# A change to a kernel

A Trainium2 kernel in raw Bass. Each change is traced through the code before it is run; then its result is given, and at the end why.

## The inputs

From the reference program:

~~~python
D_MODEL = 1024
BATCH = 1
SEQ = 256
DEPTH = 2
HEAD_DIM = 64
EPS = 1e-6
SWA_Q_HEADS = 8
SWA_KV_HEADS = 2
SWA_GROUP = SWA_Q_HEADS // SWA_KV_HEADS
WINDOW = 128
BLOCK = 128
SWA_WIDTH = SWA_Q_HEADS * HEAD_DIM
KV_WIDTH = SWA_KV_HEADS * HEAD_DIM
SSM_WIDTH = D_MODEL // 2
SSM_GROUP_CH = 16
SSM_GROUPS = SSM_WIDTH // SSM_GROUP_CH
SSM_STATE = 64
DT_MIN = 0.001
DT_MAX = 0.1
EVEN_IN = SWA_WIDTH + 2 * KV_WIDTH + SSM_WIDTH
EVEN_MIX = SWA_WIDTH + SSM_WIDTH
SB_HEADS = D_MODEL // HEAD_DIM
SB_WIDTH = SB_HEADS * HEAD_DIM
SB_BLOCK = 128
D_FF = -(-8 * D_MODEL // (3 * 256)) * 256
N_EVEN = (DEPTH + 1) // 2
N_ODD = DEPTH // 2
DEPTH_2 = 1
GLA_HEADS = 4
GLA_DK = 64
GLA_DV = 128
GLA_LOWRANK = 16
GLA_TAU = 16.0
GLA_CHUNK = 64
MOBA_HEADS = 8
MOBA_DH = 64
MOBA_BLOCK = 256
MOBA_TOPK = 3
MOBA_QCHUNK = 128
REL_BUCKETS = 32
REL_MAX_DIST = 128
MEM_LEN = 256
MEM_HEADS = 4
MEM_DH = 128
N_GROUPS = 4
EXPERTS_PER_GROUP = 8
N_EXPERTS = N_GROUPS * EXPERTS_PER_GROUP
def setup_inputs(seed=0):
    out = dict(first_inputs(seed))
    for name, value in second_inputs(seed + 1).items():
        if name != "x":
            out[name + "_2"] = value
    return out
def setup_inputs(seed=0):
    import zlib
    import numpy as np
    out = dict(_drawn_inputs(seed))
    spreads = {}
    factors = {'even_norm': 3.682,
     'q_norm': 5.761,
     'k_norm': 8.0,
     'sinks': 4.31,
     'ssm_a_re': 56.502,
     'ssm_c_im': 2.692,
     'ssm_b_glu': 8.0,
     'odd_norm': 2.729,
     'g_mem_2': 8.0,
     'g_mix_2': 3.109,
     'b_alpha_2': 3.601,
     'g_gla_head_2': 3.69,
     'g_cross_2': 8.0,
     'b_router_group_2': 28.896,
     'b_router_expert_2': 57.288,
     'g_final_2': 8.057,
     'g_moe_2': 8.0,
     'w_router_group_2': 2.77,
     'w_router_expert_2': 2.835}
    for name, (base, spread) in spreads.items():
        noise = np.random.default_rng([zlib.crc32(name.encode()), seed]).standard_normal(out[name].shape)
        drawn = base * np.exp(spread * noise) if base else spread * noise
        out[name] = __import__('jax').numpy.asarray(drawn.astype(out[name].dtype))
    for name, factor in factors.items():
        out[name] = (out[name] * factor).astype(out[name].dtype)
    return out
~~~

## The kernel

This version passes the check below. Parts that the changes do not touch are left out, as marked.

~~~python
from contextlib import ExitStack
import math
import numpy as np
import concourse.bass as bass
from concourse import mybir
F32 = mybir.dt.float32
F32R = mybir.dt.float32r
I32 = mybir.dt.int32
U32 = mybir.dt.uint32
ALU = mybir.AluOpType
ACT = mybir.ActivationFunctionType
AX = mybir.AxisListType
P = 128
T = 256
D = 1024
KT = D // P
EPS = 1e-6
NEG = -1.0e30
# ... lines 19 to 25 left out
GLA_HEADS, GLA_CHUNK, GLA_TAU = 4, 64, 16.0
MOBA_HEADS = 8
MEM_HEADS = 4
N_GROUPS, PER_GROUP, N_EXPERTS, D_EXPERT = 4, 8, 32, 512
# ... lines 30 to 32 left out
RING = 6
# ... lines 34 to 36 left out
FFN_UNITS = D_FF // UNIT
LOOP_UNITS = 4
LOOP_PIECES = 3 * LOOP_UNITS
SLOTS = 32
TEAM = P // SLOTS
# ... lines 42 to 51 left out
FIRST_PIECE = {}
# ... lines 53 to 72 left out
TILE_PLAN = ([("cols", ["v"]), ("norm0", VA * 2), ("u", ["a"] * 2), ("ssm_c", ["v"] * 2), ("ssm_w", ["a"] * 8),
# ... lines 74 to 81 left out
                ("g_kT", ["v"]), ("g_att", ["v"] * 2), ("g_kv", ["v"] * 2), ("g_o", ["a"] * 2)]
             + [("moba_s", ["v"] * 8), ("z", ["v"] * 4), ("moba_pt", VA * 4), ("moba_o", ["v"] * 2),
                ("g_oT", ["v"] * 2), ("z", ["v"] * 2), ("proj_g", ["v"] * 4), ("proj_m", ["v"] * 4),
                ("norm5", ["v"] * 4), ("mem_k", VA), ("norm6", ["v"] * 4), ("c_q", VA),
                ("c_s", ["v"] * 4), ("mem_v", VA), ("c_pt", VA * 2), ("c_o", ["v"] * 2), ("norm7", VA * 2),
                ("router", ["v"]), ("rank", ["v"])])
TILE_NO, TILE_WHO, TILE_COUNT = {}, [], {}
for _name, _who in TILE_PLAN:
    for _w in _who:
        _i = TILE_COUNT.get(_name, 0)
        TILE_NO[(_name, _i)] = len(TILE_WHO)
        TILE_COUNT[_name] = _i + 1
        TILE_WHO.append(_w)
ROW_NORM = {0: 0, 1: 8, 2: 16, 3: 24, 4: 32, 6: 40, 7: 48, 5: 56}
ROW_LOADS, MISC_LOADS = 17, 9
# ... lines 97 to 103 stand in the diff
RESIDUALS_BEFORE = {1: 1, 2: 2, 3: 3, 4: 4, 6: 5, 7: 6, 8: 7}
def bucket_ranges():
# ... lines 106 to 113 left out
        self.engine, self.sem, self.count = engine, sem, 0
    def mark(self, instruction):
        self.count += 1
        instruction.then_inc(self.sem, 1)
        return self.count
    def done(self, instruction):
        self.engine.wait_ge(self.sem, self.mark(instruction))
def build(nc, a, out):
    with ExitStack() as ctx:
        def sb(name, shape, dt=F32):
            return ctx.enter_context(nc.sbuf_tensor(name, shape, dt))
# ... lines 125 to 128 left out
        def sem(name):
            return ctx.enter_context(nc.semaphore(name))
        ring_byte = next_byte()
        ring = sb("ring", [P, SLABS, PIECE])
        X = sb("X", [P, 2, D])
        XN = sb("XN", [P, 2, D])
        HT_byte = next_byte()
        HT = sb("HT", [P, KT, T])
# ... lines 137 to 145 left out
        iota8 = sb("iota8", [P, 8])
        sinks = sb("sinks_b", [P, 16])
        router_b = sb("router_b", [P, 36])
        router_w = sb("router_w", [P, KT, 36])
# ... lines 150 to 152 left out
        moe_gain = cols[:, ROW_MOE:ROW_MOE + KT]
        bias_row = fixed[0:8, 1920:2304]
        spare_slab, gfin = sb("spare_slab", [P, PIECE]), sb("final_gain", [P, D])[:, :]
        ms = sb("ms", [P, 36])
# ... lines 157 to 232 left out
        mGT, mS, mSW, mSWT = at(0, KT, P), at(1024, 2, P), at(1280, 2, P), at(1536, T)
        mHT, mY = at(1792, 4, P), at(2816, D)
        mE, mG, mH = at(3840, 2 * UNIT), at(5200, 2 * UNIT), at(5712, 2 * UNIT)
        mRK, mAS = at(4608, 2, N_EXPERTS), at(4672, 2, N_EXPERTS)
        earlier, ones, slot_no = at(4736, P), at(4864, P), at(4992, TEAM, SLOTS)
        need = at(5120, 16)
        rounds_i = need[:, 15:16].bitcast(I32)
        rt = at(6224, 256)
# ... lines 241 to 243 left out
        ps = ctx.enter_context(nc.psum_tensor("ps", [P, 8, 512], F32))
# ... lines 245 to 250 left out
        rows_loaded, ssm_loaded, misc_loaded = sem("rows_loaded"), sem("ssm_loaded"), sem("misc_loaded")
# ... lines 252 to 257 left out
        bank_full = sem("bank_full")
        emptied = {"v": sem("vector_emptied"), "a": sem("scalar_emptied")}
        mean_sq, normed = sem("mean_square_ready"), sem("normed_ready")
# ... lines 261 to 288 left out
        s_y_read = sem("ssm_outputs_read")
        gla_st, gla_out = sem("gla_states_ready"), sem("gla_out_ready")
# ... lines 291 to 297 stand in the diff
        m_gathered, m_gt = sem("gathered_full"), {"v": sem("gathered_by_vector"), "a": sem("gathered_by_scalar")}
        m_turned, m_swt = sem("choosers_turned"), sem("choosers_ready")
# ... lines 300 to 303 left out
        m_out_full, m_added = sem("scattered_full"), [sem("scattered_added_0"), sem("scattered_added_1")]
        fin = sem("final_ready")
        v_order, a_order, g_order = sem("vector_order"), sem("scalar_order"), sem("gpsimd_order")
        def full_count(name, i):
            return TILE_NO[(name, i)] + 1
# ... lines 309 to 313 left out
        def open_tile(pe, name, i):
            n = TILE_NO[(name, i)]
            if n >= 4:
                pe.wait_ge(emptied[TILE_WHO[n - 4]], TILE_WHO[:n - 3].count(TILE_WHO[n - 4]))
            return bank(name, i)
        def full_tile(eng, name, i):
            eng.wait_ge(bank_full, full_count(name, i))
            return bank(name, i)
        def wait_emptied(eng, name, i):
            who, n = emptied_count(name, i)
            eng.wait_ge(emptied[who], n)
# ... lines 325 to 349 left out
        def _(sp):
            def load(k, src, t=0, it=None):
                if k >= RING:
                    need = k - RING + 1
# ... lines 354 to 369 left out
            def ffn(name, layer):
                base = FIRST_PIECE[name]
# ... lines 372 to 388 left out
            def moe():
# ... lines 390 to 392 left out
                def put(g, k, src):
                    base = FIRST_PIECE["moe"]
                    team0, team1 = (isinstance(g, int) and g == i for i in range(2))
                    slot = k if team0 and k < SLABS else (k + SLABS - EXTRA) % SLABS
                    if team0 and SLABS <= k < SLABS + EXTRA:
                        n = k - SLABS
                        if n == 1:
                            sp.wait_ge(bank_full, full_count("g_oT", 1))
                        elif n in (2, 3):
                            sp.wait_ge(normed, 12)
                        elif n in (4, 5):
                            sp.wait_ge(piece_used, FIRST_PIECE["mem_v"] + 2)
                        elif n == 6:
                            sp.wait_ge(bank_full, full_count("c_o", 1))
                        elif n == 7:
                            sp.wait_ge(piece_used, base)
                        elif n == 8:
                            sp.wait_ge(bank_full, full_count("router", 0))
                        sp.dma_start(spare[n].rearrange("p (k c) -> p k c", k=src.shape[1]), src)\
                            .then_inc(spare_loaded[n], 16)
                        return
                    if team0 and k < SLABS:
                        if EXPERT_FREE[k] is not None:
                            sp.wait_ge(piece_used, EXPERT_FREE[k])
                    elif team0:
                        sp.wait_ge(piece_used, base + k - SLABS - EXTRA + 1)
                    elif team1 and k < EXTRA:
                        sp.wait_ge(piece_used, base + k + TEAM_PIECES - SLABS - EXTRA + 1)
                    else:
                        sp.wait_ge(piece_used, g * TEAM_PIECES + (base + k - SLABS + 1))
                    dst = ring[:, EXPERT_SLAB[slot], :].rearrange("p (k c) -> p k c", k=src.shape[1])
                    sp.dma_start(dst, src).then_inc(expert_loaded[slot], 16)
                def rows_half(w, it, e, half):
                    return w[bass.ds(it * (TEAM * D) + e * D, D), :]\
# ... lines 427 to 452 left out
            for tb in range(2):
                sp.dma_start(X[:, tb, :], a["x"][0, tb * P:(tb + 1) * P, :]).then_inc(x_loaded[tb], 16)
# ... lines 455 to 459 left out
            for r, v in row_loads:
                n = v.shape[0] // P
                sp.dma_start(rows[r:r + n, :], v.rearrange("(r c) -> r c", c=P)).then_inc(rows_loaded, 16)
            group("u", w0, 768, 2)
            group("kv", w0, 512, 1)
# ... lines 465 to 474 stand in the diff
            group_half("glu", a["ssm_w_glu"][0])
            group_rows("even_out_b", a["even_w_out"][0][512:1024], 2)
            group_rows("even_out_a", a["even_w_out"][0][0:512], 2)
            ffn("ffn0", 0)
            for half in range(2):
                for i, name in enumerate(("odd_q", "odd_k", "odd_v")):
# ... lines 481 to 495 left out
            for tb in range(2):
                sp.wait_ge(fin, tb + 1)
                sp.dma_start(out[0, tb * P:(tb + 1) * P, :], XN[:, tb, :]).then_inc(out_stored, 16)
            sp.wait_ge(out_stored, 32)
        @block.gpsimd
        def _(pool):
# ... lines 502 to 542 left out
            pool.nop().then_inc(s_dec, 1)
            pool.wait_ge(misc_loaded, 16 * MISC_LOADS)
# ... lines 545 to 547 left out
            pool.dma_start(bias_dram, bias_row[:, :].unsqueeze(1).to_broadcast([8, P, 384])).then_inc(bias_stored, 16)
# ... lines 549 to 559 left out
            pool.nop().then_inc(swa_qn, 1)
            pool.dma_start(moe_gain, a["g_moe_2"][0].rearrange("(p k) -> p k", k=KT)).then_inc(moe_gain_loaded, 16)
            pool.wait_ge(bias_stored, 16)
            pool.wait_ge(mean_sq, 10)
            pool.dma_start(BT, bass.AP(bias_dram.tensor, offset=P - 1, ap=[[383, P], [P * 384, 8], [1, T]]))\
                .then_inc(bias_loaded, 16)
            pool.dma_start(g_gain, a["g_gla_head_2"][0].rearrange("h v -> (h v)").partition_broadcast(P))\
# ... lines 567 to 578 stand in the diff
        def _(act):
# ... lines 580 to 586 left out
            def norm_sq(n, src):
                for tb in range(2):
                    if n == 0:
                        act.wait_ge(x_loaded[tb], 16)
                    elif n == 5:
                        act.wait_ge(mem_loaded, 16)
                    else:
                        act.wait_ge(residual, 4 * RESIDUALS_BEFORE[n] - 2 + 2 * tb)
                    act.activation(XN[:, tb, :], src[:, tb, :], ACT.Square, scale=1.0 / 32,
                                   accum_out=ms[:, 2 * n + tb:2 * n + tb + 1]).then_inc(mean_sq, 1)
            def norm_columns(n, dst=HT):
                for i in (1, 3):
                    b = full_tile(act, f"norm{n}", i)
                    for kk in range(2):
                        kt = 2 * i + kk
                        ins = act.activation(dst[:, kt, :], b[:, kk * T:(kk + 1) * T], ACT.Copy,
                                             scale=cols[:, ROW_NORM[n] + kt:ROW_NORM[n] + kt + 1])
                    ins.then_inc(emptied["a"], 1)
# ... lines 605 to 612 left out
            def softmax_exp(name, S, heads, spans, scale=1.0):
                act.wait_ge(scored, ATT[name] + 1)
                for k, (c0, c1) in enumerate(spans):
                    for h in range(heads):
                        i = k * heads + h
                        ins = act.activation(S[:, h, c0:c1], S[:, h, c0:c1], ACT.Exp, bias=sm[:, 16 + i:17 + i],
                                             scale=scale, accum_out=sm[:, 32 + i:33 + i])
# ... lines 620 to 623 left out
            def norm_columns_split(n, hi=HT_hi):
                for i in range(4):
                    b = full_tile(act, f"norm{n}", i)
                    for kk in range(2):
                        kt = 2 * i + kk
                        ins = act.activation(hi[:, kt, :], b[:, kk * T:(kk + 1) * T], ACT.Copy,
                                             scale=cols[:, ROW_NORM[n] + kt:ROW_NORM[n] + kt + 1])
                    ins.then_inc(ht_hi, 1)
            def piece_hi_part(name, n, it=None):
                k = FIRST_PIECE[name] + n
                h = SPLIT_NO[k]
                turn = 16 * (k // RING + 1)
# ... lines 636 to 640 left out
            def glu(layer):
                base = layer * FFN_UNITS
# ... lines 643 to 888 left out
            def merged_hi(i):
                act.wait_ge(summed, i + 1)
                act.activation(HT_hi[:, 2 * i:2 * i + 2, :], HT[:, 2 * i:2 * i + 2, :], ACT.Copy).then_inc(summed_hi, 1)
# ... lines 892 to 903 left out
            norm_sq(6, X)
# ... lines 905 to 911 left out
            softmax_exp("c", S3, 4, ((0, T), (T, 2 * T)), scale=float(P) ** -0.5).then_inc(expd, 1)
            empty("mem_v", 1, c_v[:, :, 256:512], 2)
            pt_odd("c", PT3, 512, 4)
# ... lines 915 to 933 stand in the diff
            def first(g):
                gathered(g)
                turned(g)
            def team(g, it, look):
                act.wait_ge(m_gate, g + 1)
                act.activation(mE, ps[:, 2, :], ACT.Sigmoid).then_inc(m_sig, 1)
                act.wait_ge(m_h_turned, g + 1)
                act.activation(mHT, ps[:, 7, :].rearrange("p (a b) -> p a b", a=4), ACT.Copy).then_inc(m_ht, 1)
                act.wait_ge(m_y_full, g + 1)
                act.activation(mY[:, 0:512], ps[:, 4, :], ACT.Copy).then_inc(m_y["a"], 1)
# ... lines 944 to 950 left out
        def _(pe):
            def piece(k, n, it=None):
                turn = 16 * (k // RING + 1)
                pe.wait_ge(loaded[k % RING], turn if it is None else it * 16 + turn)
                return ring[:, k % RING, :].rearrange("p (k c) -> p k c", k=n)
            def norm(n, wait=True):
                banks = [open_tile(pe, f"norm{n}", i) for i in range(4)]
                fillers = FILLERS.get(n, (0, 0))
                for _ in range(fillers[0]):
                    pe.transpose(banks[0][:, 0:P], ident[:, :], ident[:, :])
                raw = n in RAW_NORMS or n == 7
                order = [(tb, kt) for tb in range(2) for kt in range(KT)]
                if raw:
                    order = [(tb, 2 * i + kk) for i in range(4) for tb in range(2) for kk in range(2)]
                for tb, kt in order:
                    if raw and kt % 4 == 0:
                        pe.wait_ge(residual, 4 * RESIDUALS_BEFORE[n] - 3 + 2 * tb + kt // 4)
                    elif not raw and kt == 0:
                        pe.wait_ge(normed, 2 * n + tb + 1)
                    c = (kt % 2) * T + tb * P
                    ins = pe.transpose(banks[kt // 2][:, c:c + P], (X if raw else XN)[:, tb, kt * P:(kt + 1) * P], ident[:, :])
                    if tb == kt % 2 == 1:
                        ins.then_inc(bank_full, 1)
                for _ in range(fillers[1]):
                    pe.transpose(ps[:, 4, 0:P], ident[:, :], ident[:, :])
                if wait:
                    wait_all_emptied(pe, f"norm{n}")
# ... lines 978 to 1343 left out
            for odd in range(2):
                b = open_tile(pe, "g_o", odd)
                for tb, hp in ((tb, hp) for tb in range(2) for hp in range(2)):
# ... lines 1347 to 1349 left out
                    for e in range(2):
                        n = 2 * tb + e
                        if n:
                            ins = pe.matmul(b[64 * e:64 * e + 64, c:c + P],
                                            g_x[3][hh:hh + 64, hp, 64 * n:64 * n + 64],
                                            g_st[hh:hh + 64, hp, n - 1, :], start=False, stop=True,
                                            skip_group_check=True)
# ... lines 1357 to 1399 left out
            for t in range(2):
                b = open_tile(pe, "c_o", t)
# ... lines 1402 to 1406 left out
                                        PT3[:, h, kb * T:(kb + 1) * T], start=(kb == 0), stop=(kb == 1))
                ins.then_inc(bank_full, 1)
# ... lines 1409 to 1424 stand in the diff
            pe.matmul(b[:, 32:64], ones, mAS[:, 0, :], start=True, stop=False)
# ... lines 1426 to 1446 stand in the diff
                def take(n):
                    nonlocal k
                    team0 = isinstance(g, int) and g == 0
# ... lines 1450 to 1459 left out
                def pay(ins):
                    nonlocal owed
                    if owed:
                        ins.then_inc(piece_used, TEAM)
# ... lines 1464 to 1469 stand in the diff
                            for e in range(TEAM):
                                own = slice(e * SLOTS, (e + 1) * SLOTS)
                                ins = pe.matmul(ps[own, 2 + up, :], mGT[:, kt, own], w[e][:, k4, :],
                                                start=(kt == 0), stop=(kt == KT - 1))
# ... lines 1474 to 1479 stand in the diff
                    for half in range(2):
                        for f in range(2):
                            ins = pe.transpose(ps[:, 7, (2 * half + f) * P:(2 * half + f + 1) * P],
                                               mH[:, half * UNIT + f:(half + 1) * UNIT:2], ident[:, :])
                    ins.then_inc(m_h_turned, 1)
                def down(half):
                    w = [take(2) for e in range(TEAM)]
                    for f in range(2):
                        for c in range(2):
                            for e in range(TEAM):
                                own = slice(e * SLOTS, (e + 1) * SLOTS)
                                ins = pe.matmul(ps[own, 4 + c, :], mHT[:, 2 * half + f, own],
                                                w[e][:, f, c * 512:(c + 1) * 512], start=(half == f == 0),
# ... lines 1493 to 1500 stand in the diff
                gate_or_up(1)
                pe.wait_ge(m_up, g + 1)
                pe.nop().then_inc(piece_used, TEAM)
                turn_hidden()
                pe.wait_ge(m_added[1], g + 1)
                pe.wait_ge(m_ht, g + 1)
                down(0)
# ... lines 1508 to 1514 stand in the diff
                for tb in range(2):
                    for half in range(2):
                        ins = pe.matmul(ps[:, 2 + 2 * tb + half, :], mSWT[:, tb * P:(tb + 1) * P],
                                        mY[:, half * 512:(half + 1) * 512], start=True, stop=True)
                        pay(ins)
                    ins.then_inc(m_out_full, 1)
                if look:
# ... lines 1522 to 1528 stand in the diff
            o = Order(ve, v_order)
            def rsqrt(m, y):
                t = sm[:, 120:120 + m.shape[1]]
                o.done(ve.tensor_scalar(m, m, EPS, None, ALU.add))
                o.done(ve.tensor_scalar(y.bitcast(I32), m.bitcast(I32), -0.5, float(0x5F3759DF), ALU.mult, ALU.add))
# ... lines 1534 to 1536 left out
                    o.done(ve.scalar_tensor_tensor(y, t, 1.5, y, ALU.add, ALU.mult))
            def norm(n, src):
# ... lines 1539 to 1544 stand in the diff
                    return
                for tb in range(2):
                    ve.tensor_scalar(XN[:, tb, :], src[:, tb, :], y[:, tb:tb + 1], None, ALU.mult).then_inc(normed, 1)
            def keep_roots(n):
                ve.wait_ge(root_full, RAW_NORMS.index(n) + 1)
                o.done(ve.tensor_copy(roots[n][1], ps[:, 4, 0:T]))
            def norm_columns(n, dst=HT):
                for i in (0, 2):
                    b = full_tile(ve, f"norm{n}", i)
# ... lines 1554 to 1557 left out
                    ins.then_inc(emptied["v"], 1)
            def empty(name, i, dst, rearr=None, scale=None, n=512):
# ... lines 1560 to 1562 left out
                if scale is None:
                    ve.tensor_copy(dst, b).then_inc(emptied["v"], 1)
                else:
                    ve.tensor_scalar(dst, b, scale, None, ALU.mult).then_inc(emptied["v"], 1)
            def out_lo_part(name, i, first, lo):
                b = full_tile(ve, name, i).rearrange("p (a b) -> p a b", a=2)
                ve.wait_ge(out_hi, 2 * SPLIT_TILES.index(name) + i + 1)
                ve.tensor_tensor(lo, b, MT_hi[:, first:first + 2, :].bitcast(F32), ALU.subtract).then_inc(emptied["v"], 1)
# ... lines 1571 to 1637 left out
                    def step(ins, c):
                        ins.then_inc(glu_step, 1)
                        ve.wait_ge(glu_step, nth(2, c))
# ... lines 1641 to 2128 left out
            maxima(S3, 4, spans, scale=float(P) ** -0.5)
# ... lines 2130 to 2132 left out
            pt_even("c", PT3, 512, 4)
            piece_lo_part("c_out", 1)
# ... lines 2135 to 2222 stand in the diff
                    ve.wait_ge(m_turned, g + 1)
                    choose(g + 1, it + 1)
                gate, up = ps[:, 2, :], ps[:, 3, :]
# ... lines 2226 to 2229 left out
                ve.tensor_tensor(mH, mG, up, ALU.mult).then_inc(m_hid, 1)
                ve.wait_ge(m_y_full, g + 1)
                ve.tensor_copy(mY[:, 512:1024], ps[:, 5, :]).then_inc(m_y["v"], 1)
                if look:
                    gathered(g + 1)
                for tb in range(2):
                    ve.wait_ge(m_out_full, g * 2 + (tb + 1))
                    ve.wait_ge(m_added[tb], g + 1)
                    for half in range(2):
                        xs = X[:, tb, half * 512:(half + 1) * 512]
                        ins = ve.tensor_tensor(xs, xs, ps[:, 2 + 2 * tb + half, :], ALU.add)
                    ins.then_inc(m_added[tb], 1)
                if not look:
# ... lines 2243 to 2251 stand in the diff
            ve.wait_ge(gfin_loaded, 16)
            norm(8, X)
            for tb in range(2):
                ve.wait_ge(normed, 18)
                ve.tensor_tensor(XN[:, tb, :], XN[:, tb, :], gfin, ALU.mult).then_inc(fin, 1)
_INS = ["x", "even_norm", "even_w_in", "q_norm", "k_norm", "sinks", "ssm_a_re", "ssm_a_im", "ssm_b_re", "ssm_b_im",
# ... lines 2258 to 2260 left out
        "g_cross_2", "w_cq_2", "w_ckv_2", "w_co_2", "g_moe_2", "w_router_group_2", "b_router_group_2",
        "w_router_expert_2", "b_router_expert_2", "w_exp_gate_2", "w_exp_up_2", "w_exp_down_2", "g_final_2"]
# ... lines 2263 to 2277 left out
~~~

## The check

Each version is built for the chip and then run in the instruction-level simulator with its race detector on. The run must end, and the outputs must be finite and agree with the reference within bounds. A version can fail by a data race, a semaphore race, a deadlock, NaN or inf, wrong values, a read of memory that it has not written, or a refusal by the build. The simulator fills memory that was never written with NaN and refuses most reads of bytes that still belong to an earlier tile.

## Change 1, to the kernel above

~~~diff
--- before.py
+++ after.py
@@ -97,7 +97,7 @@
 RESIDUAL_NO = {"even_out": 0, "ffn0": 1, "odd_out": 2, "ffn1": 3, "mix_out": 4, "c_out": 5, "moe": 6}
 ROW_D, ROW_BGLU, ROW_BALPHA, ROW_QN, ROW_KN, ROW_ARE, ROW_AIM, ROWS = 64, 68, 72, 74, 75, 76, 92, 108
 ROW_MOE, COLS = ROWS, ROWS + KT
-ROUTE_FILLERS = 60, 28
+ROUTE_FILLERS = 22, 6
 GLU_FILLERS = 56
 FILLERS = {}
 RAW_NORMS = (1, 2, 3, 4)
@@ -291,7 +291,7 @@
         out_hi = sem("attention_out_hi_made")
         summed, summed_hi, merged = sem("branches_summed"), sem("merged_hi_made"), sem("merged_ready")
         r_sig = sem("gla_r_sigmoid")
-        rt_arg, rt_exp, rt_w = sem("router_args"), sem("router_exp"), sem("route_w_ready")
+        rt_root, rt_arg, rt_exp, rt_w = sem("router_roots"), sem("router_args"), sem("router_exp"), sem("route_w_ready")
         moe_consts, ranked = sem("moe_constants"), sem("ranks_and_rounds_ready")
         m_step, m_sel, m_round = sem("moe_vector_step"), sem("slots_chosen"), sem("ranks_lowered")
         m_pick = sem("plain_choosers_made")
@@ -465,10 +465,10 @@
             group("q", w0, 0, 2)
             sp.dma_start(sinks[:, 0:8], a["sinks"][0].partition_broadcast(P)).then_inc(misc_loaded, 16)
             sp.dma_start(sinks[:, 8:16], a["sinks"][0].partition_broadcast(P)).then_inc(misc_loaded, 16)
-            sp.dma_start(router_b[:, 0:4], a["b_router_group_2"][0].partition_broadcast(P)).then_inc(misc_loaded, 16)
-            sp.dma_start(router_b[:, 4:36], a["b_router_expert_2"][0].partition_broadcast(P)).then_inc(misc_loaded, 16)
-            sp.dma_start(router_w[:, :, 0:4], a["w_router_group_2"][0].rearrange("(k p) n -> p k n", p=P)).then_inc(misc_loaded, 16)
-            sp.dma_start(router_w[:, :, 4:36], a["w_router_expert_2"][0].rearrange("(k p) n -> p k n", p=P)).then_inc(misc_loaded, 16)
+            sp.dma_start(router_b[:, 32:36], a["b_router_group_2"][0].partition_broadcast(P)).then_inc(misc_loaded, 16)
+            sp.dma_start(router_b[:, 0:32], a["b_router_expert_2"][0].partition_broadcast(P)).then_inc(misc_loaded, 16)
+            sp.dma_start(router_w[:, :, 32:36], a["w_router_group_2"][0].rearrange("(k p) n -> p k n", p=P)).then_inc(misc_loaded, 16)
+            sp.dma_start(router_w[:, :, 0:32], a["w_router_expert_2"][0].rearrange("(k p) n -> p k n", p=P)).then_inc(misc_loaded, 16)
             sp.dma_start(alr_w[:, :, :], a["w_in_2"][0].rearrange("(k p) n -> p k n", p=P)[:, :, OFF_ALR:OFF_ALR + 16]).then_inc(misc_loaded, 16)
             sp.dma_start(alpha_w[:, :], a["w_alpha_up_2"][0]).then_inc(misc_loaded, 16)
             sp.dma_start(relT[:, :], a["rel_bias_2"].rearrange("b h -> h b"), allow_slow_non_contiguous=True).then_inc(misc_loaded, 16)
@@ -567,12 +567,12 @@
                 .then_inc(gain_loaded, 16)
             pool.wait_ge(bank_full, full_count("g_oT", 1))
             pool.dma_start(mem_raw, a["mem_2"][0].rearrange("(b p) d -> p b d", p=P)).then_inc(mem_loaded, 16)
-            pool.wait_ge(normed, 16)
+            pool.wait_ge(bank_full, full_count("c_o", 1))
             o.mark(pool.memset(ones, 1.0))
             o.done(pool.memset(earlier, 1.0))
             pool.affine_select(out=earlier, in_=earlier, compare_op=ALU.is_gt, fill=0.0, base=0,
                                pattern=[[1, P]], channel_multiplier=-1)
-            pool.iota(slot_no, [[0, TEAM], [1, SLOTS]], base=0, channel_multiplier=0,
+            pool.iota(slot_no, [[0, TEAM], [1, SLOTS]], base=1, channel_multiplier=0,
                       allow_small_or_imprecise_dtypes=True).then_inc(moe_consts, 1)
             pool.dma_start(gfin, a["g_final_2"].partition_broadcast(P)).then_inc(gfin_loaded, 16)
         @block.scalar
@@ -915,19 +915,26 @@
             piece_hi_part("c_out", 1)
             for i in range(2):
                 out_hi_part("c_o", i, 2 * i)
+            norm_sq(7, X)
             norm_columns(7)
-            norm_sq(7, X)
+            act.wait_ge(rt_root, 1)
             for tb in range(2):
-                act.wait_ge(rt_arg, tb + 1)
+                act.activation(XN[:, tb, :].rearrange("p (k c) -> p c k", k=KT),
+                               X[:, tb, :].rearrange("p (c k) -> p c k", k=KT), ACT.Copy,
+                               scale=ms[:, 32 + tb:33 + tb]).then_inc(normed, 1)
+            act.wait_ge(rt_arg, 1)
+            for tb in range(2):
                 q = rt[:, 128 * tb:128 * tb + 128]
-                act.activation(q[:, 60:64], q[:, 0:4], ACT.Exp, bias=q[:, 64:65], accum_out=q[:, 65:66])
-                act.activation(q[:, 66:67], q[:, 67:68], ACT.Exp).then_inc(rt_exp, 1)
+                act.activation(q[:, 88:92], q[:, 32:36], ACT.Exp, bias=q[:, 93:94], accum_out=q[:, 92:93])
+                act.activation(q[:, 94:95], q[:, 120:121], ACT.Exp).then_inc(rt_exp, 1)
             def gathered(g):
-                act.wait_ge(m_gathered, g + 1)
-                for kt in range(4):
-                    ins = act.activation(mGT[:, kt, :], ps[:, 0, kt * P:(kt + 1) * P], ACT.Copy,
-                                         scale=moe_gain[:, kt:kt + 1])
-                ins.then_inc(m_gt["a"], 1)
+                for half in range(2):
+                    act.wait_ge(m_gathered, g * 2 + (half + 1))
+                    for k4 in range(2):
+                        kt = 4 * half + k4
+                        ins = act.activation(mGT[:, kt, :], ps[:, half, k4 * P:(k4 + 1) * P], ACT.Copy,
+                                             scale=moe_gain[:, kt:kt + 1])
+                    ins.then_inc(m_gt["a"], 1)
             def turned(g):
                 act.wait_ge(m_turned, g + 1)
                 act.activation(mSWT, ps[:, 6, 0:T], ACT.Copy).then_inc(m_swt, 1)
@@ -1409,16 +1416,18 @@
             wait_all_emptied(pe, "c_o")
             output_part_split("c_out", range(2), 0, 0, 1, MT_hi, lambda kt: c_lo[:, kt, :])
             output_done("c_out")
-            norm(7)
+            norm(7, wait=False)
             b = open_tile(pe, "router", 0)
-            for tb in range(2):
-                for kt in range(KT):
+            for kt in range(KT):
+                if kt % 2 == 0:
+                    wait_emptied(pe, "norm7", kt // 2)
+                for tb in range(2):
                     ins = pe.matmul(b[:, tb * 64:tb * 64 + 36], HT[:, kt, tb * P:(tb + 1) * P], router_w[:, kt, :],
-                                    start=(kt == 0), stop=(kt == KT - 1))
+                                    start=(kt == 0), stop=(kt == KT - 1), skip_group_check=True)
             ins.then_inc(bank_full, 1)
             for _ in range(ROUTE_FILLERS[0]):
                 pe.transpose(ps[:, 4, 0:P], ident[:, :], ident[:, :])
-            pe.wait_ge(rt_w, 2)
+            pe.wait_ge(rt_w, 1)
             pe.wait_ge(moe_consts, 1)
             b = open_tile(pe, "rank", 0)
             pe.matmul(b[:, 0:32], earlier, mAS[:, 0, :], start=True, stop=True)
@@ -1426,21 +1435,27 @@
             pe.matmul(b[:, 32:64], earlier, mAS[:, 1, :], start=False, stop=True)
             pe.matmul(b[:, 64:96], ones, mAS[:, 0, :], start=True, stop=False)
             pe.matmul(b[:, 64:96], ones, mAS[:, 1, :], start=False, stop=True).then_inc(bank_full, 1)
-            def gather(g, pay=lambda ins: None):
+            def gather(g, halves, pay=lambda ins: None):
+                pe.wait_ge(m_pick, g * 2 + 2)
+                for half in halves:
+                    for k4 in range(4):
+                        kt = 4 * half + k4
+                        for tb in range(2):
+                            ins = pe.matmul(ps[:, half, k4 * P:(k4 + 1) * P], XN[:, tb, kt * P:(kt + 1) * P],
+                                            mS[:, tb, :], start=(tb == 0), stop=(tb == 1))
+                            pay(ins)
+                    ins.then_inc(m_gathered, 1)
+            def turn(g):
                 pe.wait_ge(m_sel, g + 1)
-                for kt in range(KT):
-                    for tb in range(2):
-                        ins = pe.matmul(ps[:, kt // 4, (kt % 4) * P:(kt % 4 + 1) * P], XN[:, tb, kt::KT],
-                                        mS[:, tb, :], start=(tb == 0), stop=(tb == 1))
-                        pay(ins)
-                ins.then_inc(m_gathered, 1)
-            def turn(g):
                 for tb in range(2):
                     ins = pe.transpose(ps[:, 6, tb * P:(tb + 1) * P], mSW[:, tb, :], ident[:, :])
                 ins.then_inc(m_turned, 1)
             def first(g):
-                gather(g)
-                turn(g)
+                if isinstance(g, int):
+                    gather(g, (0,))
+                else:
+                    gather(g, (0, 1))
+                    turn(g)
             def team(g, it, look):
                 k = 0
                 owed = False
@@ -1464,6 +1479,9 @@
                     owed = False
                 def gate_or_up(up):
                     for half in range(2):
+                        if not up:
+                            pe.wait_ge(m_gt["a"], g * 2 + (half + 1))
+                            pe.wait_ge(m_gt["v"], g * 2 + (half + 1))
                         w = [take(KT // 2) for e in range(TEAM)]
                         for k4 in range(KT // 2):
                             kt = KT // 2 * half + k4
@@ -1474,6 +1492,9 @@
                                 pay(ins)
                         if half == 0:
                             ins.then_inc(piece_used, TEAM)
+                        if half == up == 0 and isinstance(g, int) and g == 0:
+                            gather(g, (1,))
+                            turn(g)
                     ins.then_inc(m_up if up else m_gate, 1)
                 def turn_hidden():
                     pe.wait_ge(m_hid, g + 1)
@@ -1493,8 +1514,6 @@
                                                 stop=(half == f == 1))
                                 pay(ins)
                     ins.then_inc(m_y_full if half else piece_used, 1 if half else TEAM)
-                pe.wait_ge(m_gt["a"], g + 1)
-                pe.wait_ge(m_gt["v"], g + 1)
                 pe.wait_ge(m_added[0], g + 1)
                 gate_or_up(0)
                 owed = True
@@ -1508,7 +1527,7 @@
                 down(1)
                 owed = True
                 if look:
-                    gather(g + 1, pay)
+                    gather(g + 1, (0, 1), pay)
                 pe.wait_ge(m_swt, g + 1)
                 pe.wait_ge(m_y["a"], g + 1)
                 pe.wait_ge(m_y["v"], g + 1)
@@ -1522,7 +1541,7 @@
                     turn(g + 1)
             for _ in range(ROUTE_FILLERS[1]):
                 pe.transpose(ps[:, 4, 0:P], ident[:, :], ident[:, :])
-            pe.wait_ge(ranked, 1)
+            pe.wait_ge(normed, 16)
             over_teams(pe, first, team, peel=True)
         @block.vector
         def _(ve):
@@ -1539,6 +1558,9 @@
                 y = ms[:, 18 + 2 * n:20 + 2 * n]
                 ve.wait_ge(mean_sq, 2 * n + 2)
                 rsqrt(ms[:, 2 * n:2 * n + 2], y)
+                if n == 7:
+                    ve.nop().then_inc(rt_root, 1)
+                    return
                 if n in RAW_NORMS:
                     ve.nop().then_inc(normed, 2)
                     ve.tensor_copy(roots[n][0], y.unsqueeze(2).to_broadcast([P, 2, P])).then_inc(root_rows, 1)
@@ -2135,88 +2157,91 @@
             for i in range(2):
                 out_lo_part("c_o", i, 2 * i, c_lo[:, 2 * i:2 * i + 2, :])
             add_residual(5)
+            route = rt.rearrange("p (b c) -> p b c", b=2)
+            o.mark(ve.memset(route[:, :, 36:40], NEG))
             norm_columns(7)
             norm(7, X)
             rb = full_tile(ve, "router", 0)
-            qs = [rt[:, 128 * tb:128 * tb + 128] for tb in range(2)]
-            def both(*steps):
-                for step in steps:
-                    for q in qs:
-                        o.mark(step(q))
+            block_of = lambda c0, c1: [rt[:, 128 * tb + c0:128 * tb + c1] for tb in range(2)]
+            numbers = lambda c0, c1: route[:, :, c0:c1].bitcast(U32)
+            def best8(c0, values, found):
+                for v, m in zip(block_of(*values), block_of(c0, c0 + 8)):
+                    o.mark(ve.max(m, v))
                 ve.wait_ge(v_order, o.count)
-            idx = lambda q: q[:, 76:84].bitcast(U32)
-            for tb, q in enumerate(qs):
-                o.mark(ve.memset(q[:, 4:8], NEG))
-                y = ms[:, 32 + tb:33 + tb]
-                o.mark(ve.scalar_tensor_tensor(q[:, 0:4], rb[:, 64 * tb:64 * tb + 4], y, router_b[:, 0:4], ALU.mult, ALU.add))
-                o.mark(ve.scalar_tensor_tensor(q[:, 8:40], rb[:, 64 * tb + 4:64 * tb + 36], y, router_b[:, 4:36],
-                                               ALU.mult, ALU.add))
+                for v, m, i in zip(block_of(*values), block_of(c0, c0 + 8), block_of(found, found + 8)):
+                    o.mark(ve.max_index(i.bitcast(U32), m, v))
+                ve.wait_ge(v_order, o.count)
+            logits = route[:, :, 0:32].rearrange("p b (g e) -> p b g e", g=N_GROUPS)
+            in_group, group_is = route[:, :, 96:104], route[:, :, 56:60]
+            for tb in range(2):
+                o.mark(ve.scalar_tensor_tensor(rt[:, 128 * tb:128 * tb + 36], rb[:, 64 * tb:64 * tb + 36],
+                                               ms[:, 32 + tb:33 + tb], router_b[:, :], ALU.mult, ALU.add))
             ve.wait_ge(v_order, o.count)
             ve.nop().then_inc(emptied["v"], 1)
-            both(lambda q: ve.max(q[:, 68:76], q[:, 0:8]))
-            both(lambda q: ve.max_index(idx(q), q[:, 68:76], q[:, 0:8]))
-            both(lambda q: ve.tensor_scalar(q[:, 64:65], q[:, 68:69], -1.0, None, ALU.mult),
-                 lambda q: ve.tensor_copy(q[:, 84:85], idx(q)[:, 0:1]))
-            both(lambda q: ve.tensor_scalar(q[:, 48:52], iota8[:, 0:4], q[:, 84:85], None, ALU.is_equal))
-            both(lambda q: ve.tensor_scalar(q[:, 40:48], q[:, 8:16], q[:, 48:49], None, ALU.mult))
-            for g in range(1, N_GROUPS):
-                both(lambda q: ve.scalar_tensor_tensor(q[:, 40:48], q[:, 8 + 8 * g:16 + 8 * g], q[:, 48 + g:49 + g],
-                                                       q[:, 40:48], ALU.mult, ALU.add))
-            both(lambda q: ve.max(q[:, 68:76], q[:, 40:48]))
-            both(lambda q: ve.max_index(idx(q), q[:, 68:76], q[:, 40:48]))
-            for q in qs:
-                ve.tensor_tensor(q[:, 67:68], q[:, 69:70], q[:, 68:69], ALU.subtract).then_inc(rt_arg, 1)
-            both(lambda q: ve.tensor_copy(q[:, 84:86], idx(q)[:, 0:2]))
-            both(lambda q: ve.tensor_scalar(q[:, 16:24], iota8[:, :], q[:, 84:85], None, ALU.is_equal),
-                 lambda q: ve.tensor_scalar(q[:, 24:32], iota8[:, :], q[:, 85:86], None, ALU.is_equal))
-            both(lambda q: ve.tensor_tensor(q[:, 16:24], q[:, 16:24], q[:, 24:32], ALU.add))
-            for tb, q in enumerate(qs):
-                for g in range(N_GROUPS):
-                    ins = ve.tensor_scalar(mAS[:, tb, 8 * g:8 * g + 8], q[:, 16:24], q[:, 48 + g:49 + g], None, ALU.mult)
-                ins.then_inc(rt_w, 1)
+            best8(40, (32, 40), 48)
+            o.done(ve.tensor_copy(route[:, :, 60:61], numbers(48, 49)))
+            o.done(ve.tensor_tensor(group_is, iota8[:, 0:4].unsqueeze(1).to_broadcast([P, 2, 4]),
+                                    route[:, :, 60:61].to_broadcast([P, 2, 4]), ALU.is_equal))
+            by_expert = route[:, :, 64:96].rearrange("p b (e g) -> p b e g", g=N_GROUPS)
+            o.done(ve.tensor_tensor(by_expert, logits.rearrange("p b g e -> p b e g"),
+                                    group_is.unsqueeze(2).to_broadcast([P, 2, PER_GROUP, N_GROUPS]), ALU.mult))
+            o.done(ve.tensor_reduce(in_group, by_expert, AX.X, ALU.add))
+            best8(104, (96, 104), 112)
+            o.mark(ve.tensor_tensor(route[:, :, 120:121], route[:, :, 105:106], route[:, :, 104:105], ALU.subtract))
+            o.mark(ve.tensor_scalar(route[:, :, 93:94], route[:, :, 40:41], -1.0, None, ALU.mult))
+            o.done(ve.tensor_copy(route[:, :, 121:123], numbers(112, 114)))
+            ve.nop().then_inc(rt_arg, 1)
+            expert_is = route[:, :, 64:80].rearrange("p b (k e) -> p b k e", k=2)
+            either = route[:, :, 80:88]
+            per_group = lambda v: v.rearrange("p b (g e) -> p b g e", g=N_GROUPS)
+            spread = [P, 2, N_GROUPS, PER_GROUP]
+            groups = group_is.unsqueeze(3).to_broadcast(spread)
+            o.done(ve.tensor_tensor(expert_is, iota8[:, :].unsqueeze(1).unsqueeze(1).to_broadcast([P, 2, 2, PER_GROUP]),
+                                    route[:, :, 121:123].unsqueeze(3).to_broadcast([P, 2, 2, PER_GROUP]), ALU.is_equal))
+            o.done(ve.tensor_tensor(either, expert_is[:, :, 0], expert_is[:, :, 1], ALU.add))
+            ve.tensor_tensor(per_group(mAS), groups, either.unsqueeze(2).to_broadcast(spread), ALU.mult).then_inc(rt_w, 1)
             ve.wait_ge(rt_exp, 2)
-            both(lambda q: ve.reciprocal(q[:, 86:87], q[:, 65:66]),
-                 lambda q: ve.tensor_scalar(q[:, 87:88], q[:, 66:67], 1.0, None, ALU.add))
-            both(lambda q: ve.reciprocal(q[:, 87:88], q[:, 87:88]))
-            both(lambda q: ve.tensor_tensor(q[:, 87:88], q[:, 87:88], q[:, 86:87], ALU.mult))
-            both(lambda q: ve.tensor_tensor(q[:, 88:89], q[:, 87:88], q[:, 66:67], ALU.mult))
-            both(lambda q: ve.tensor_scalar(q[:, 0:8], iota8[:, :], q[:, 84:85], q[:, 87:88], ALU.is_equal, ALU.mult),
-                 lambda q: ve.tensor_scalar(q[:, 8:16], iota8[:, :], q[:, 85:86], q[:, 88:89], ALU.is_equal, ALU.mult))
-            both(lambda q: ve.tensor_tensor(q[:, 0:8], q[:, 0:8], q[:, 8:16], ALU.add))
-            both(*(lambda q, g=g: ve.tensor_scalar(q[:, 96 + 8 * g:104 + 8 * g], q[:, 0:8], q[:, 48 + g:49 + g], None,
-                                                   ALU.mult) for g in range(N_GROUPS)))
+            rw = route[:, :, 0:32]
+            o.done(ve.scalar_tensor_tensor(route[:, :, 95:96], route[:, :, 94:95], 1.0, route[:, :, 92:93], ALU.add, ALU.mult))
+            o.done(ve.reciprocal(route[:, :, 123:124], route[:, :, 95:96]))
+            o.done(ve.tensor_tensor(route[:, :, 124:125], route[:, :, 123:124], route[:, :, 94:95], ALU.mult))
+            o.done(ve.tensor_tensor(expert_is, expert_is, route[:, :, 123:125].unsqueeze(3).to_broadcast([P, 2, 2, PER_GROUP]),
+                                    ALU.mult))
+            o.done(ve.tensor_tensor(either, expert_is[:, :, 0], expert_is[:, :, 1], ALU.add))
+            o.mark(ve.tensor_tensor(per_group(rw), groups, either.unsqueeze(2).to_broadcast(spread), ALU.mult))
             b = full_tile(ve, "rank", 0)
             fl = lambda v: v.rearrange("p a b -> p (a b)")
             o.done(ve.scalar_tensor_tensor(fl(mRK), b[:, 0:64], 1.0, fl(mAS), ALU.add, ALU.mult))
-            o.mark(ve.tensor_scalar(mRK, mRK, -1.0, None, ALU.add))
-            ve.tensor_reduce(need[:, 0:1], b[:, 64:96], AX.X, ALU.max).then_inc(emptied["v"], 1)
-            wait_emptied(ve, "rank", 0)
-            o.done(ve.tensor_scalar(need[:, 4:12], iota8[:, :], float(SLOTS), need[:, 0:1], ALU.mult, ALU.is_lt))
-            o.done(ve.tensor_reduce(need[:, 1:2], need[:, 4:12], AX.X, ALU.add))
-            ve.tensor_copy(rounds_i, need[:, 1:2]).then_inc(ranked, 1)
-            rw = rt.rearrange("p (b c) -> p b c", b=2)[:, :, 96:128]
+            def count_rounds():
+                ve.tensor_reduce(need[:, 0:1], b[:, 64:96], AX.X, ALU.max).then_inc(emptied["v"], 1)
+                wait_emptied(ve, "rank", 0)
+                for tb in range(2):
+                    ve.nop().then_inc(m_added[tb], 1)
+                o.done(ve.tensor_scalar(need[:, 4:12], iota8[:, :], float(SLOTS), need[:, 0:1], ALU.mult, ALU.is_lt))
+                o.done(ve.tensor_reduce(need[:, 1:2], need[:, 4:12], AX.X, ALU.add))
+                ve.tensor_copy(rounds_i, need[:, 1:2]).then_inc(ranked, 1)
             def lower(r):
                 ve.tensor_scalar(mRK, mRK, -float(SLOTS), None, ALU.add).then_inc(m_round, 1)
                 ve.wait_ge(m_round, r)
             def choose(g, it):
-                for tb in range(2):
-                    rk = mRK[:, tb, bass.ds(it * TEAM, TEAM)].unsqueeze(2).to_broadcast([P, TEAM, SLOTS])
-                    ve.tensor_tensor(mS[:, tb, :].rearrange("p (e c) -> p e c", e=TEAM), rk, slot_no, ALU.is_equal)\
-                        .then_inc(m_pick, 1)
+                by_slot = lambda v: v.rearrange("p b (e c) -> p b e c", e=TEAM)
+                of_team = lambda v: v[:, :, bass.ds(it * TEAM, TEAM)].unsqueeze(3).to_broadcast([P, 2, TEAM, SLOTS])
+                ve.tensor_tensor(by_slot(mS), of_team(mRK), slot_no.unsqueeze(1).to_broadcast([P, 2, TEAM, SLOTS]), ALU.is_equal)\
+                    .then_inc(m_pick, 2)
                 ve.wait_ge(m_pick, g * 2 + 2)
-                for tb in range(2):
-                    w = rw[:, tb, bass.ds(it * TEAM, TEAM)].unsqueeze(2).to_broadcast([P, TEAM, SLOTS])
-                    ins = ve.tensor_tensor(mSW[:, tb, :].rearrange("p (e c) -> p e c", e=TEAM),
-                                           mS[:, tb, :].rearrange("p (e c) -> p e c", e=TEAM), w, ALU.mult)
-                ins.then_inc(m_sel, 1)
+                ve.tensor_tensor(by_slot(mSW), by_slot(mS), of_team(rw), ALU.mult).then_inc(m_sel, 1)
             def gathered(g):
-                ve.wait_ge(m_gathered, g + 1)
-                for kt in range(4, KT):
-                    ins = ve.tensor_scalar(mGT[:, kt, :], ps[:, 1, (kt - 4) * P:(kt - 3) * P],
-                                           moe_gain[:, kt:kt + 1], None, ALU.mult)
-                ins.then_inc(m_gt["v"], 1)
+                for half in range(2):
+                    ve.wait_ge(m_gathered, g * 2 + (half + 1))
+                    for k4 in range(2, 4):
+                        kt = 4 * half + k4
+                        ins = ve.tensor_scalar(mGT[:, kt, :], ps[:, half, k4 * P:(k4 + 1) * P],
+                                               moe_gain[:, kt:kt + 1], None, ALU.mult)
+                    ins.then_inc(m_gt["v"], 1)
             def first(g):
                 choose(g, 0)
+                if isinstance(g, int):
+                    count_rounds()
                 gathered(g)
             def team(g, it, look):
                 if look:
@@ -2243,9 +2268,6 @@
                     ve.wait_ge(m_added[0], g + 2)
                     ve.wait_ge(m_added[1], g + 2)
                     ve.nop()
-            ve.wait_ge(ranked, 1)
-            for tb in range(2):
-                ve.nop().then_inc(m_added[tb], 1)
             ve.wait_ge(moe_gain_loaded, 16)
             over_teams(ve, first, team, lower)
             ve.nop().then_inc(residual, 4)
~~~

### Trace

1. Hunks in order.
 - Filler counts drop to 22 and 6.
 - Semaphore `rt_root` is added.
 - `router_b` and `router_w` move groups to columns 32:36 and experts to 0:32.
 - GpSimd constants wait on `c_o` 1, and `slot_no` has base 1.
 - ScalarE runs `norm_sq(7, X)` before `norm_columns(7)`, writes a permuted, scaled XN, uses new rt columns, and `gathered` works per half.
 - TensorE: `norm(7, wait=False)`, the router loop goes kt outside tb, `rt_w` target is 1, `gather` takes halves and reads XN, half 1 of g=0 moves inside `gate_or_up`, and the `ranked` wait becomes `normed` 16.
 - VectorE: `norm` 7 returns early, the routing arithmetic is rewritten, `choose` and `gathered` change, and the `m_added` increments move into `count_rounds`.

2. Router columns. The DMAs fill 32:36 and 0:32, 36 in all, in both weight and bias, still four loads of `misc_loaded`. The matmul writes `tb*64 : tb*64+36`. VectorE reads `rb[:, 64*tb:64*tb+36]` with `router_b[:, :]`. Logits 0:32 and groups 32:36 agree with `best8(40, (32, 40), 48)`, and 36:40 hold NEG. Consistent.

3. Constants. Are ranks and slots still aligned? `mRK` is (rank+1)·A with no subtraction, and slots run 1..32. An unassigned token holds 0 and matches nothing. Rank 32 holds 33 and becomes 1 after one `lower`, while 0 becomes -32. The match holds. What else uses the bytes of `ones` at the moved memset is in left-out lines.

4. XN and `ms`. `y` for n=7 is `ms[:, 32:34]`, which ScalarE reads after `rt_root` 1. `rsqrt` ends its steps with `o.done` in the printed lines, and the nop follows. ScalarE stores XN[k·128+c] = X[8c+k], so `XN[:, tb, kt*P:(kt+1)*P]` equals the old `kt::KT` columns. The Square outputs in XN precede on the same engine and are ordered through `mean_sq` and `rt_root`. `norm(7)` on TensorE is raw and reads X, not XN. Two increments take `normed` to 16, the same total as before, so `normed` 18 at the end still stands.

5. Router operand readiness. With `wait=False`, is HT written before it is read? kt=0 calls `wait_emptied(pe, "norm7", 0)`, kt=2 tile 1, kt=4 tile 2, kt=6 tile 3. Each tile's emptying increment follows its two HT columns. The router tile is four after `norm7` 0, whose emptying `open_tile` requires. Those waits close the question.

6. Router accumulation. The loop is now:
 `for kt in range(KT)` … `for tb in range(2)` … `start=(kt == 0), stop=(kt == KT - 1), skip_group_check=True`.
 Both outputs, columns 0:36 and 64:100, lie in one bank `b` and cover all four quadrants. The Trainium skill's PSUM page states that a first matmul clears the written-bits of the whole 2 KiB bank on its quadrants, not only of its own columns. By hand:
 - kt=0, tb=0, start: all bits cleared, 0:36 written and their bits set.
 - kt=0, tb=1, start: all bits cleared again, those of 0:36 included; 64:100 written and set.
 - kt=1, tb=0, no start: bits of 0:36 are clear, so the kt=1 product overwrites the kt=0 product and sets the bits.
 - kt=1, tb=1, no start: bits of 64:100 are set, so it adds.
 - kt=4, a middle trip: both add.
 - kt=7: both add and stop. Columns 0:36 hold kt 1..7 and columns 64:100 hold kt 0..7.
 Before, tb was outside: block 0 finished all eight before block 1's start, and clearing bits leaves data alone. Now tokens 0..127 lose 128 of the 1024 features in every router logit. Everything stays finite. `skip_group_check=True` turns off the group check and restores no bits.

7. Does anything later repair this? VectorE forms `rb * ms + router_b` directly for both blocks. The group choice, top two experts, and `exp` weights all follow from it. The biases are scaled up strongly, so some choices could survive, but the weights from logit differences still move, for half of the tokens.

8. rt scratch. `by_expert` covers 64:96; 93 is written only after the `tensor_reduce` was waited on. ScalarE writes 88:92, 92 and 94 while VectorE writes 64:80 and 80:88; disjoint. `rw` overwrites 0:32 after `rt_exp` 2, and ScalarE read only 32:36, 93 and 120. Weights are 1/((1+e)S) and e times that; correct algebra.

9. Semaphores for g=0. TensorE gathers half 0 (`m_gathered` 1); both engines raise `m_gt` to 1; gate half 0 runs; then `gather(g, (1,))` gives 2 and `turn` waits `m_sel` 1, already reachable. Gate half 1 waits 2. For g=1 targets are 3 and 4; for a middle g=5, 11 and 12. `m_pick` rises by 2 per `choose`, matching `g*2 + 2`. No cycle appears. Bodies of `over_teams` are left out.

10. Rank bank. `count_rounds` reads `b[:, 64:96]` after `m_pick` released TensorE into bank 0. Whether `rank` lies in bank 0 depends on left-out plan lines. Gate writes to bank 2 wait for `m_added[0]`, which follows the emptying.

11. Split evacuation. ScalarE now reads `ps[:, half, 0:256]` and VectorE `ps[:, half, 256:512]`, released by the same `m_gathered` value. Previously they read banks 0 and 1 separately. The Trainium skill's PSUM page counts unordered ScalarE and VectorE reads of one bank and quadrant as a collision on silicon, even at disjoint columns. Nothing printed orders them. Whether a detector of races between accesses reports two reads is not shown; this is a second real fault, later in the program.

12. Weighing. The router fault comes first in program order and happens on every schedule: block 0's logits lack kt=0. The same-bank reads come later and depend on overlap and on read pairs being reported. Forecast: the run ends finite, with the expert mixture wrong for the first 128 tokens beyond the bounds. The chief alternative is a reported bank conflict.

Verdict before the run: it gives wrong values (chance of passing: 6 in 100).

### Result

The version failed with a data race.

~~~text
PsumBankConflict: PSUM bank conflict (core 0): Activation READ(ps) and the earlier DVE READ(ps) both use PSUM bank 0, partitions 0-31, and nothing orders them: the earlier instruction is DVE instruction #831 and engine Activation is only synchronized with DVE instructions through #824.
Prior Instruction I-10262 : DVE TensorScalarPtr out=[dt.float32@arena_set+384:[[16900, 128], [1, 128]]] in=[dt.float32@ps_set+384:[[4096, 128], [1, 128]], dt.float32@cols_set+111:[[116, 128], [1, 1]]] op0=AluOpType.mult reverse0=False op1=AluOpType.bypass reverse1=False apply_transpose=False is_tensor_scalar_addr=False is_scalar_tensor_tensor=False is_tensor_tensor_scan=False negate_second_output=False  update:S[gathered_by_vector]++1
Current Instruction I-2139 : ACT Activation wait:S[gathered_full]>=1 out=[dt.float32@arena_set:[[16900, 128], [1, 128]]] in=[dt.float32@ps_set:[[4096, 128], [1, 128]], 0, dt.float32@cols_set+108:[[116, 128], [1, 1]], 0] func=ActivationFunctionType.Copy 
~~~

## Trying a fix

Step 11 found it: DVE #831 reads `ps_set+384`, Activation I-2139 `ps_set+0`, both bank 0, DVE known only through #824. One engine per bank restores separation without serialising halves. Step 6's second `start` is mended too: one bank clear must serve both router blocks.

~~~diff
--- before.py
+++ after.py
@@ -929,11 +929,9 @@
                 act.activation(q[:, 94:95], q[:, 120:121], ACT.Exp).then_inc(rt_exp, 1)
             def gathered(g):
-                for half in range(2):
-                    act.wait_ge(m_gathered, g * 2 + (half + 1))
-                    for k4 in range(2):
-                        kt = 4 * half + k4
-                        ins = act.activation(mGT[:, kt, :], ps[:, half, k4 * P:(k4 + 1) * P], ACT.Copy,
-                                             scale=moe_gain[:, kt:kt + 1])
-                    ins.then_inc(m_gt["a"], 1)
+                act.wait_ge(m_gathered, g * 2 + 1)
+                for kt in range(4):
+                    ins = act.activation(mGT[:, kt, :], ps[:, 0, kt * P:(kt + 1) * P], ACT.Copy,
+                                         scale=moe_gain[:, kt:kt + 1])
+                ins.then_inc(m_gt["a"], 1)
             def turned(g):
                 act.wait_ge(m_turned, g + 1)
@@ -1424,5 +1422,5 @@
                 for tb in range(2):
                     ins = pe.matmul(b[:, tb * 64:tb * 64 + 36], HT[:, kt, tb * P:(tb + 1) * P], router_w[:, kt, :],
-                                    start=(kt == 0), stop=(kt == KT - 1), skip_group_check=True)
+                                    start=(kt == tb == 0), stop=(kt == KT - 1), skip_group_check=True)
             ins.then_inc(bank_full, 1)
             for _ in range(ROUTE_FILLERS[0]):
@@ -1481,6 +1479,5 @@
                     for half in range(2):
                         if not up:
-                            pe.wait_ge(m_gt["a"], g * 2 + (half + 1))
-                            pe.wait_ge(m_gt["v"], g * 2 + (half + 1))
+                            pe.wait_ge(m_gt["v" if half else "a"], g + 1)
                         w = [take(KT // 2) for e in range(TEAM)]
                         for k4 in range(KT // 2):
@@ -2232,11 +2229,9 @@
                 ve.tensor_tensor(by_slot(mSW), by_slot(mS), of_team(rw), ALU.mult).then_inc(m_sel, 1)
             def gathered(g):
-                for half in range(2):
-                    ve.wait_ge(m_gathered, g * 2 + (half + 1))
-                    for k4 in range(2, 4):
-                        kt = 4 * half + k4
-                        ins = ve.tensor_scalar(mGT[:, kt, :], ps[:, half, k4 * P:(k4 + 1) * P],
-                                               moe_gain[:, kt:kt + 1], None, ALU.mult)
-                    ins.then_inc(m_gt["v"], 1)
+                ve.wait_ge(m_gathered, g * 2 + 2)
+                for kt in range(4, KT):
+                    ins = ve.tensor_scalar(mGT[:, kt, :], ps[:, 1, (kt - 4) * P:(kt - 3) * P],
+                                           moe_gain[:, kt:kt + 1], None, ALU.mult)
+                ins.then_inc(m_gt["v"], 1)
             def first(g):
                 choose(g, 0)
~~~

ScalarE reads only bank 0 and VectorE only bank 1. Each `m_gt` count rises once per team, so both gate targets are `g + 1`; with g=0, `gather(g, (1,))` precedes the wait for VectorE, so no cycle forms. The router's second block overwrites on cleared bits, then adds. Remaining risks are the bodies of `over_teams`, where the `ranked` wait is not printed, and values computed by the rewritten routing. These weigh less than the two mended faults. Chance of passing: 81 in 100.

The patched version passed the check.

The run confirms that the patched version passes; it was not run on a chip. The patch cures the bank fault: ScalarE and VectorE no longer share a gathered bank. It gives up the change's sharing of each half between both engines, but keeps the split gather. The router's `start=(kt == tb == 0)` passed along with it and was not tested alone. The forecast's `over_teams` risk concerned left-out lines.

## Why change 1 failed

The deciding rule comes from the Trainium skill's PSUM page and the check's message: two engines must be ordered per bank × 32-partition quadrant, reads against reads included. Before the change, ScalarE read `ps[:, 0, ...]` and VectorE `ps[:, 1, ...]`.

A chip would be harmed when the reads overlap: the page measured `PSUM_COLLISION` and wrong data for ScalarE-read with VectorE-read.

The trace in hindsight. Step 12 went wrong in its forecast: "the run ends finite". That the router fault comes first in program order and happens on every schedule holds, but it does not follow that this fault is reported first. Wrong logits raise no error on the way; they show only when the finished outputs are compared. An unordered bank access stops the run where it is met.

Step 12 also said the reads "depend on overlap and on read pairs being reported". The detector asks whether anything orders them, and no printed line does. Step 11 had the exact lines but left open whether two reads are reported, though the PSUM page counts them as a collision.

Step 6's arithmetic stands by the PSUM page. No run shows its fault alone, as the conflict was reported first and the patched version mends both together.

To carry over. When a change splits PSUM evacuation between ScalarE and VectorE, list the bank and quadrants each reads per signal: column halves of one bank still conflict where the reads share a quadrant and nothing orders them. Rank a value fault, seen only at the final comparison, after an unordered bank access that stops the run.
